# A change to a kernel

A Trainium2 kernel in Tile for eight cores. Each change is traced through the code before it is run; then its result is given, and at the end why.

## The reference

~~~python
import jax, jax.numpy as jnp
from jax import lax
import numpy as np
D_MODEL = 2048
BATCH = 1
SEQ = 256
DEPTH = 2
CHUNK = 64
RET_HEADS = 8
RET_HEAD_DIM = D_MODEL // 16
RET_WIDTH = RET_HEADS * RET_HEAD_DIM
LRU_WIDTH = D_MODEL // 2
LRU_GROUPS = 16
LRU_GROUP_DIM = LRU_WIDTH // LRU_GROUPS
CONV_W = 4
LRU_C = 8.0
MIX_WIDTH = RET_WIDTH + LRU_WIDTH
IN_WIDTH = 4 * RET_WIDTH + 2 * LRU_WIDTH
D_FF = ((8 * D_MODEL // 3 + 255) // 256) * 256
ROPE_BASE = 10000.0
EPS = 1e-6
kernel_name = "hybrid_retention_rglru_swiglu"
def _rmsnorm(x, g):
    xf = x.astype(jnp.float32)
    y = xf * lax.rsqrt(jnp.mean(xf * xf, axis=-1, keepdims=True) + EPS)
    return (y * g.astype(jnp.float32)).astype(x.dtype)
def _rotary(t, pos):
    dk = t.shape[-1]
    inv = 1.0 / (ROPE_BASE ** (jnp.arange(0, dk, 2, dtype=jnp.float32) / dk))
    ang = pos[:, None] * inv[None, :]
    cos = jnp.cos(ang)[None, :, None, :]
    sin = jnp.sin(ang)[None, :, None, :]
    t1, t2 = t[..., : dk // 2], t[..., dk // 2:]
    return jnp.concatenate([t1 * cos - t2 * sin, t1 * sin + t2 * cos], axis=-1)
def _retention(q, k, v, g, gn_g):
    B, T, _ = q.shape
    H, dk, C = RET_HEADS, RET_HEAD_DIM, CHUNK
    nc = T // C
    pos = jnp.arange(T, dtype=jnp.float32)
    q = _rotary(q.reshape(B, T, H, dk), pos)
    k = _rotary(k.reshape(B, T, H, dk), pos) * (dk ** -0.5)
    v = v.reshape(B, T, H, dk)
    qc = q.reshape(B, nc, C, H, dk)
    kc = k.reshape(B, nc, C, H, dk)
    vc = v.reshape(B, nc, C, H, dk)
    log_g = jnp.log1p(-jnp.exp2(-5.0 - jnp.arange(H, dtype=jnp.float32)))
    idx = jnp.arange(C, dtype=jnp.float32)
    dist = jnp.abs(idx[:, None] - idx[None, :])
    d_intra = jnp.exp(log_g[:, None, None] * dist)
    scores = jnp.einsum('bnahd,bnchd->bnhac', qc, kc) * d_intra
    o_intra = jnp.einsum('bnhac,bnche->bnahe', scores, vc)
    k_dec = jnp.exp(log_g[:, None] * (C - 1.0 - idx)[None, :])
    u = jnp.einsum('bnchd,hc,bnche->nbhde', kc, k_dec, vc)
    chunk_dec = jnp.exp(log_g * C)[None, :, None, None]
    def step(s, u_j):
        return chunk_dec * s + u_j, s
    _, s_in = lax.scan(step, jnp.zeros(u.shape[1:], u.dtype), u)
    q_dec = jnp.exp(log_g[:, None] * (idx + 1.0)[None, :])
    o_cross = jnp.einsum('bnahd,ha,nbhde->bnahe', qc, q_dec, s_in)
    o = (o_intra + o_cross).reshape(B, T, H, dk)
    mu = jnp.mean(o, axis=-1, keepdims=True)
    var = jnp.mean(jnp.square(o - mu), axis=-1, keepdims=True)
    on = ((o - mu) * lax.rsqrt(var + EPS)).reshape(B, T, RET_WIDTH) * gn_g
    return on * jax.nn.silu(g)
def _rg_lru_branch(xb, yb, conv_w, conv_b, wa, ba, wx, bx, lam, norm_g):
    B, T, W = xb.shape
    xp = jnp.pad(xb, ((0, 0), (CONV_W - 1, 0), (0, 0)))
    xc = conv_b + sum(xp[:, j:j + T] * conv_w[j] for j in range(CONV_W))
    xg = xc.reshape(B, T, LRU_GROUPS, LRU_GROUP_DIM)
    r = jax.nn.sigmoid(jnp.einsum('btgi,gij->btgj', xg, wa).reshape(B, T, W) + ba)
    i = jax.nn.sigmoid(jnp.einsum('btgi,gij->btgj', xg, wx).reshape(B, T, W) + bx)
    log_a = -LRU_C * r * jax.nn.softplus(-lam)
    a = jnp.exp(log_a)
    b = jnp.sqrt(-jnp.expm1(2.0 * log_a)) * (i * xc)
    def comb(left, right):
        a1, b1 = left
        a2, b2 = right
        return a1 * a2, a2 * b1 + b2
    _, h = lax.associative_scan(comb, (a, b), axis=1)
    y = h * jax.nn.gelu(yb)
    y = y * lax.rsqrt(jnp.mean(y * y, axis=-1, keepdims=True) + EPS)
    return y * norm_g
def setup_float32(seed: int = 0) -> dict:
    key = jax.random.key(0)
    ks = jax.random.split(key, 20)
    f32 = jnp.float32
    def nrm(k, shape, scale):
        return jax.random.normal(k, shape, f32) * scale
    def gain(k, shape):
        return 1.0 + 0.02 * jax.random.normal(k, shape, f32)
    u = jax.random.uniform(ks[13], (DEPTH, LRU_WIDTH), f32, 0.9, 0.999)
    a0 = u ** (1.0 / LRU_C)
    lam = jnp.log(a0) - jnp.log1p(-a0)
    return {
        "x": nrm(ks[0], (BATCH, SEQ, D_MODEL), 1.0),
        "norm1_g": gain(ks[1], (DEPTH, D_MODEL)),
        "w_in": nrm(ks[2], (DEPTH, D_MODEL, IN_WIDTH), D_MODEL ** -0.5),
        "ret_gn_g": gain(ks[3], (DEPTH, RET_WIDTH)),
        "lru_conv_w": nrm(ks[4], (DEPTH, CONV_W, LRU_WIDTH), CONV_W ** -0.5),
        "lru_conv_b": nrm(ks[5], (DEPTH, LRU_WIDTH), 0.01),
        "lru_wa": nrm(ks[6], (DEPTH, LRU_GROUPS, LRU_GROUP_DIM, LRU_GROUP_DIM), LRU_GROUP_DIM ** -0.5),
        "lru_ba": nrm(ks[7], (DEPTH, LRU_WIDTH), 0.01),
        "lru_wx": nrm(ks[8], (DEPTH, LRU_GROUPS, LRU_GROUP_DIM, LRU_GROUP_DIM), LRU_GROUP_DIM ** -0.5),
        "lru_bx": nrm(ks[9], (DEPTH, LRU_WIDTH), 0.01),
        "lru_lambda": lam,
        "lru_norm_g": gain(ks[10], (DEPTH, LRU_WIDTH)),
        "w_out": nrm(ks[11], (DEPTH, MIX_WIDTH, D_MODEL), MIX_WIDTH ** -0.5),
        "norm2_g": gain(ks[12], (DEPTH, D_MODEL)),
        "ffn_w_gate": nrm(ks[14], (DEPTH, D_MODEL, D_FF), D_MODEL ** -0.5),
        "ffn_w_up": nrm(ks[15], (DEPTH, D_MODEL, D_FF), D_MODEL ** -0.5),
        "ffn_w_down": nrm(ks[16], (DEPTH, D_FF, D_MODEL), D_FF ** -0.5),
        "final_g": gain(ks[17], (D_MODEL,)),
    }
def reference_float32(x, norm1_g, w_in, ret_gn_g, lru_conv_w, lru_conv_b, lru_wa, lru_ba,
              lru_wx, lru_bx, lru_lambda, lru_norm_g, w_out, norm2_g,
              ffn_w_gate, ffn_w_up, ffn_w_down, final_g):
    f32 = jnp.float32
    R, L = RET_WIDTH, LRU_WIDTH
    for l in range(DEPTH):
        h = _rmsnorm(x, norm1_g[l])
        p = (h @ w_in[l]).astype(f32)
        q, k, v, g, xb, yb = jnp.split(p, [R, 2 * R, 3 * R, 4 * R, 4 * R + L], axis=-1)
        o_ret = _retention(q, k, v, g, ret_gn_g[l].astype(f32))
        o_lru = _rg_lru_branch(xb, yb, lru_conv_w[l].astype(f32), lru_conv_b[l].astype(f32),
                               lru_wa[l].astype(f32), lru_ba[l].astype(f32),
                               lru_wx[l].astype(f32), lru_bx[l].astype(f32),
                               lru_lambda[l].astype(f32), lru_norm_g[l].astype(f32))
        mix = jnp.concatenate([o_ret, o_lru], axis=-1).astype(x.dtype)
        x = x + mix @ w_out[l]
        h = _rmsnorm(x, norm2_g[l])
        x = x + (jax.nn.silu(h @ ffn_w_gate[l]) * (h @ ffn_w_up[l])) @ ffn_w_down[l]
    return _rmsnorm(x, final_g)
_drawn_inputs = setup_float32
def setup_float32(seed=0):
    import zlib
    import numpy as np
    out = dict(_drawn_inputs(seed))
    spreads = {}
    factors = {'ret_gn_g': 5.821,
     'lru_ba': 21.531,
     'lru_bx': 8.0,
     'lru_norm_g': 3.199,
     'norm2_g': 3.268,
     'final_g': 7.986}
    for name, (base, spread) in spreads.items():
        noise = np.random.default_rng([zlib.crc32(name.encode()), seed]).standard_normal(out[name].shape)
        drawn = base * np.exp(spread * noise) if base else spread * noise
        out[name] = __import__('jax').numpy.asarray(drawn.astype(out[name].dtype))
    for name, factor in factors.items():
        out[name] = (out[name] * factor).astype(out[name].dtype)
    return out
def setup_inputs():
    return {k: jnp.asarray(v).astype(jnp.bfloat16) for k, v in setup_float32(0).items()}
def reference(**inputs):
    out = reference_float32(**{k: v.astype(jnp.float32) for k, v in inputs.items()})
    return jax.tree.map(lambda v: v.astype(jnp.bfloat16), out)
~~~

## The kernel

This version passes the check below. Parts that the changes do not touch are left out, as marked.

~~~python
import numpy as np
import concourse.bass as bass
from concourse import mybir
BF = mybir.dt.bfloat16
F32 = mybir.dt.float32
ALU = mybir.AluOpType
ACTF = mybir.ActivationFunctionType
EIGHT = ("core_a", "core_b", "hbm")
EPS = 1e-6
T, TH, D, NS = 256, 128, 2048, 16
FF = 704
def input_shard_spec():
    last2 = (None, EIGHT)
    return {
        "w_out": (None, None, EIGHT),
        "ffn_w_gate": (None, None, EIGHT),
        "ffn_w_up": (None, None, EIGHT),
        "ffn_w_down": (None, EIGHT, None),
        "ret_gn_g": last2,
        "lru_conv_w": (None, None, EIGHT),
        "lru_conv_b": last2,
        "lru_wa": (None, EIGHT, None, None),
# ... lines 23 to 47 left out
class Eng:
    def __init__(self, eng, key, order):
        self._e, self._k, self._o = eng, key, order
    def __getattr__(self, nm):
        f = getattr(self._e, nm)
        if nm in ("partition_id", "snap", "dma_start"):
            return f
        def call(*a, **k):
            self._o.op(self._k, nm, a, k)
            return f(*a, **k)
        return call
class Order:
    LAT = {"V": 0.127, "A": 0.14, "G": 0.1, "P": 0.2}
    def __init__(self, warm):
        self.now = 0.0
        self.at = {}
        self.chains = []
        self.warm = warm
        self.queue = []
        self.head = 0
        self.busy = 1.0
        self.landed = {}
        self.free = {"V": 0.0, "A": 0.0, "G": 0.0, "P": 0.0}
        self.ready = {}
        self.step = 0.0
    @staticmethod
    def cost(key, nm, out, aps, a, k):
        n = int(np.prod(out.shape[1:]))
        psum = any("ps" == x.tensor.name[:2] for x in aps)
        if key == "P":
            return n * 0.000521 * (4 if nm == "matmul" and aps[-1].dtype == F32 else 2 if aps[-1].dtype == F32 else 1)
        if nm == "bn_aggr" or nm == "memset":
            return 0.07
        if nm in ("bn_stats", "tensor_reduce", "tensor_tensor_scan"):
            n = int(np.prod(aps[1].shape[1:])) * (2 if nm == "tensor_tensor_scan" else 1)
        if key == "V":
            ptr = sum(hasattr(x, "tensor") for x in a[2:4]) if nm == "tensor_scalar" else 0
            if nm == "tensor_scalar" and not psum and ptr < 2:
                n /= 2
            return 0.069 + n / 960 + 0.06 * ptr * (n > 1)
        if key == "A":
            return (0.052 if psum else 0.094) + n / 1200 + 0.08 * sum(hasattr(k.get(x), "tensor") for x in ("bias", "scale"))
        return 0.1 + n * 0.0022 if n > 1 else 0.505
    def op(self, key, nm, a, k):
        aps = [x for x in (*a, *k.values()) if hasattr(x, "tensor")]
        if not aps:
            return
        out = aps[0]
        t = max([self.free[key]] + [self.ready.get(x.tensor.name, 0.0) for x in aps[1:]])
        if key == "P":
            t = max(t, self.now)
        e = t + self.cost(key, nm, out, aps, a, k)
        self.free[key] = e
        if key == "P":
            self.now = e
        outs = [out] + ([k["accum_out"]] if "accum_out" in k else [])
        for o in outs:
            self.ready[o.tensor.name] = e + self.LAT[key]
        self.step = max(self.step, e + self.LAT[key])
    def _next(self, busy, i):
        return max(busy, self.queue[i][0] + 1.2) + self.queue[i][1]
    def dma_to(self, t):
        while self.head < len(self.queue) and max(self.busy, self.queue[self.head][0] + 1.2) < t:
            self.busy = self._next(self.busy, self.head)
            self.landed[self.head] = self.busy + 1.75
            self.head += 1
    def sent(self, src, dst, dur):
        t = max(self.free["G"], self.ready.get(src.tensor.name, self.now)) + 0.45
        self.free["G"] = t
        self.dma_to(t + 1.2)
        self.busy = max(self.busy, t) + dur
        self.ready[dst.tensor.name] = self.busy + 0.35
        return self.busy + 0.35
    def arrival(self, i):
        self.dma_to(self.now)
        b = self.busy
        for k in range(self.head, i + 1):
            b = self._next(b, k)
            self.landed[k] = b + 1.75
        return self.landed[i]
    def until_landed(self, i):
        while self.arrival(i) > self.now:
            t = min([self.arrival(i)] + [self._wake(c) for c in self.chains])
            self.idle(t)
            self.due()
    def fire(self, ev, dt=0.0):
        self.at[ev] = self.step
    def fire_at(self, ev, t):
        self.at[ev] = t
    def spawn(self, gen, dt=0.0):
        self.chains.append([self.now + dt, gen, self.now + dt])
    def _wake(self, c):
        return max(c[2], self.at.get(c[0], 1e9)) if isinstance(c[0], str) else c[0]
    def due(self):
        while True:
            ready = [c for c in self.chains if self._wake(c) <= self.now]
            if not ready:
                return
            c = min(ready, key=self._wake)
            try:
                w = self._wake(c)
                self.step = w
                y = next(c[1])
                c[2] = self.step
                c[0] = y if isinstance(y, str) else self.step if y is None else max(w, self.now) + y
            except StopIteration:
                self.chains.remove(c)
    def until(self, ev):
        self.due()
        while self.at.get(ev, 1e9) > self.now:
            t = min([self.at.get(ev, 1e9)] + [self._wake(c) for c in self.chains])
            assert t < 1e8, ev
            self.idle(t)
            self.due()
    def idle(self, t):
        while t - self.now > 1.5:
            self.warm()
        self.now = max(t, self.now)
    def run(self, gen):
        for _ in gen:
            self.due()
    def drain(self):
        while self.chains:
            self.idle(max(self.now, min(self._wake(c) for c in self.chains)))
            self.due()
def kernel(tc, ins, outs):
    nc = tc.nc
    SP = nc.sync
    sch = Order(None)
    V, A, G, PE = (Eng(e, k, sch) for e, k in ((nc.vector, "V"), (nc.scalar, "A"), (nc.gpsimd, "G"), (nc.tensor, "P")))
# ... lines 178 to 183 left out
    AX = mybir.AxisListType
    I32 = mybir.dt.int32
    def bc(ap, n):
        return ap.unsqueeze(1).to_broadcast([ap.shape[0], n, ap.shape[1]])
    def bcl(ap, n):
        return ap.unsqueeze(2).to_broadcast([ap.shape[0], ap.shape[1], n])
# ... lines 190 to 197 left out
    ):
        def psum(shape, dt=F32, pool=pp):
            t = pool.tile([128, 512], F32, name="ps")
            n = int(np.prod(shape[1:]))
            ap = t[:]
            if dt != F32:
                ap = ap.bitcast(dt)
            ap = ap[: shape[0], :n]
            if len(shape) == 3:
                ap = ap.rearrange("p (a b) -> p a b", a=shape[1])
            return ap
        def cpsum(shape, dt=F32):
            return psum(shape, dt, pcp)
        def work(shape, dt, name, bufs=None):
            return sp.tile(shape, dt, name=name, **({"bufs": bufs} if bufs else {}))
        xbuf = [[xp.tile([128, 8, 128 + 2 * c], BF, name=f"xbuf{h}_{c}") for c in range(2)] for h in range(2)]
        rbuf = [xp.tile([128, 8, TH], BF, name=f"rbuf{h}") for h in range(2)]
        lbuf = [xp.tile([128, 8, 130], BF, name=f"lbuf{h}") for h in range(2)]
        pbuf = [xp.tile([128, 8, TH], BF, name=f"pbuf{h}") for h in range(2)]
        dbuf = [[xp.tile([128, 8, 128], BF, name=f"dbuf{h}_{c}") for c in range(2)] for h in range(2)]
        fbuf = [xp.tile([128, 8, 258], BF, name=f"fbuf{h}") for h in range(2)]
        psend = [xp.tile([128, 8, TH], BF, name=f"psend{h}") for h in range(2)]
        dsend = [xp.tile([128, 2, 8, 128], BF, name=f"dsend{h}") for h in range(2)]
        ot = xp.tile([128, 8, 256], BF, name="ot")
        win = [wp.tile([128, NS, 256], BF, name=f"win{j}") for j in range(3)]
        wout = wp.tile([128, NS, 256], BF, name="wout")
        ta = wp.tile([128, NS, 768], BF, name="wgu_a")
        tu = wp.tile([128, NS, 256], BF, name="wgu_u")
        tg = wp.tile([128, NS, 384], BF, name="wgu_g")
        FOFF = [0, 128, 320, 448, 576, 256]
        wdn = [wp.tile([128, D], BF, name=f"wdn{k}") for k in range(6)]
        hhq = [wp.tile([128, TH], BF, name=f"hhq{h}") for h in range(2)]
# ... lines 230 to 232 left out
        SYNC = mybir.DependencyInfo(mybir.DependencyClass.Sync, mybir.DependencyReason.DATA)
        stream = []
        DEPTH = 4
        keys = {}
        def load(out_ap, in_ap, key=None):
            i = SP.dma_start(out=out_ap, in_=in_ap)
            if len(stream) >= DEPTH:
                tc.add_manual_dep(i.ins, stream[-DEPTH].name, SYNC, reason="pace")
            stream.append(i.ins)
            n = 2 * int(np.prod(out_ap.shape)) * (1 if out_ap.dtype == BF else 2)
            keys[key] = len(sch.queue)
            sch.queue.append([sch.now, n / 331e3])
        shared = [t[:] for t in (*xbuf[0], *xbuf[1], *rbuf, *lbuf, *pbuf, *dbuf[0], *dbuf[1], *fbuf)]
        with tc.collective(replica_groups=[list(range(8))], shared_outs=shared, sems=34) as cc:
            sem_it = iter(cc.sems)
            def send(dst, src):
                sem = next(sem_it)
                inc = cc.remote_dma_broadcast_einops(dst, src, remote_sem=sem, repeat="R p f -> S p R f")
                cc.wait_inc(sem, inc, acquire=[dst])
                return sch.sent(src, dst, 8 * 2 * int(np.prod(src.shape)) / 360e3)
            def send_a2a(dst, src):
                sem = next(sem_it)
                inc = cc.remote_dma_broadcast_einops(dst, src, remote_sem=sem, rearrange="R P S F -> S P R F")
                cc.wait_inc(sem, inc, acquire=[dst])
                return sch.sent(src, dst, 2 * int(np.prod(src.shape)) / 360e3)
# ... lines 258 to 260 left out
            def load_x(h):
                for q in range(2):
                    load(xt[h][:, q * 1024 : (q + 1) * 1024], xv[:, h, q * 1024 : (q + 1) * 1024], f"x{h}")
            load_x(0)
            eye = cp.tile([128, 128], F32, name="eye")
            A.dma_start(out=eye[:], in_=eye_d[:, :])
            g1r = cp.tile([16, 128], BF, name="g1r")
            A.dma_start(out=g1r[:], in_=ins["norm1_g"][0].rearrange("(s p) -> s p", p=128))
            tiny = cp.tile([128, 1], F32, name="tiny")
# ... lines 270 to 280 left out
            rsl = {}
            for nm, e, p in (("v", V, pidv), ("g", G, pidg), ("a", A, pida)):
                rsl[nm] = [e.snap(((p >> 1) + (4 - j)) & 3) for j in range(3)]
            rv_, rg_, ra_ = rsl["v"], rsl["g"], rsl["a"]
            def load_win(l, j):
                W = ins["w_in"][l].rearrange("(s p) c -> p s c", p=128)
                for sl in S4:
                    load(win[j][:, sl], W[:, sl, bass.ds(wcol[j], 256)], f"win{l}{j}")
            def load_wout(l):
                W = ins["w_out"][l].rearrange("(s p) c -> p s c", p=128)
                for sl in S4:
                    load(wout[:, sl], W[:, sl], f"wout{l}")
            def load_gu(l, part):
                Wg = ins["ffn_w_gate"][l].rearrange("(s p) c -> p s c", p=128)
                Wu = ins["ffn_w_up"][l].rearrange("(s p) c -> p s c", p=128)
                for sl in S4 if part == 0 else S2:
                    if part == 0:
                        load(ta[:, sl, 0:320], Wg[:, sl, 0:320])
                        load(tu[:, sl], Wu[:, sl, 0:256], f"gu{l}0")
                    else:
                        load(tg[:, sl], Wg[:, sl, 320:704])
                        load(ta[:, sl, 320:768], Wu[:, sl, 256:704], f"gu{l}1")
            def load_dn(l):
                W = ins["ffn_w_down"][l]
                for q in range(2):
                    for k in range(6):
                        n = 128 if k < 5 else 64
                        load(wdn[k][0:n, q * 1024 : (q + 1) * 1024], W[FOFF[k] : FOFF[k] + n, q * 1024 : (q + 1) * 1024], f"dn{l}{q}")
            load_win(0, 0)
            load_win(0, 1)
            load_win(0, 2)
            rot = cp.tile([128, 2, T], F32, name="rot")
            load(rot[:], rot_d[:, :, :])
            load_x(1)
            dec = cp.tile([128, 2, 128], F32, name="dec")
            load(dec[:], dec_d[bass.ds(pid * 128, 128)])
            xo = cp.tile([128, 2, 256], BF, name="xo")
            load(xo[:], xv[:, :, bass.ds(pid * 256, 256)])
            load_wout(0)
            load_gu(0, 0)
            load_gu(0, 1)
            fg = cp.tile([128, 256], BF, name="fg")
            load(fg[:], ins["final_g"][:].partition_broadcast(128))
            eyeb = cp.tile([128, 128], BF, name="eyeb")
            V.tensor_copy(eyeb[:], eye[:])
            ones = cp.tile([128, 128], F32, name="ones")
            V.memset(ones[:], 1.0)
            mhalf = cp.tile([128, 1], F32, name="mhalf")
            V.memset(mhalf[:], -0.5)
            onec = cp.tile([128, 1], BF, name="onec")
            V.memset(onec[:], 1.0)
            g1c = cp.tile([128, 16], F32, name="g1c")
# ... lines 333 to 335 left out
            NR = 26
            prm = cp.tile([NR, 128], BF, name="prm")
            rows = {}
            nrow = 0
            def prow(nm, n, ap):
                nonlocal nrow
                G.dma_start(out=prm[nrow : nrow + n], in_=ap)
                rows[nm] = nrow
                nrow += n
            prow("cw", 8, ins["lru_conv_w"].rearrange("l j p -> (l j) p"))
# ... lines 346 to 353 left out
            wax = cp.tile([128, 2, 2, 128], BF, name="wax")
            G.memset(wax[:], 0.0)
            for j, nm in enumerate(("lru_wa", "lru_wx")):
                for g in range(2):
                    G.dma_start(
                        out=wax[g * 64 : (g + 1) * 64, :, j, g * 64 : (g + 1) * 64],
                        in_=ins[nm][:, g].rearrange("l i j -> i l j"),
                    )
            pcol = cp.tile([128, NR], F32, name="pcol")
            cbb = cp.tile([128, 2], BF, name="cbb")
            lf = cp.tile([128, 2], F32, name="lf")
            l1 = cp.tile([128, 2], F32, name="l1")
            ca = cp.tile([128, 2], F32, name="ca")
            cpos = cp.tile([128, 2], F32, name="cpos")
            c2a = cp.tile([128, 2], F32, name="c2a")
            hb_ = cp.tile([128, 4], F32, name="hb_")
            hgn = cp.tile([128, 2], F32, name="hgn")
            hng = cp.tile([128, 2], F32, name="hng")
            cwd = cp.tile([128, 2, 4, 128], BF, name="cwd")
            wg = cp.tile([128, 2, 2, 4, 128], BF, name="wg")
            def col(nm, i=0, n=1):
                r = rows[nm] + i
                return pcol[:, r : r + n]
            def late_consts():
# ... lines 378 to 397 left out
                V.tensor_scalar(hb_[:], hb_[:], 0.5, None, ALU.mult)
                V.tensor_scalar(l1[:], col("lam", 0, 2), -1.0, 0.0, ALU.mult, ALU.max)
                V.tensor_tensor(l1[:], l1[:], lf[:], ALU.add)
                V.tensor_scalar(ca[:], l1[:], -4.0, None, ALU.mult)
# ... lines 402 to 408 left out
            def warm():
                p = cpsum([128, 128])
                for _ in range(8):
                    PE.matmul(p, eyeb[:], eyeb[:], start=True, stop=True)
# ... lines 413 to 417 left out
            def rsqrt_vec(dst, src):
                xh = work([128, 1], F32, "nr_x")
                y = work([128, 1], F32, "nr_y")
                t = work([128, 1], F32, "nr_t")
                V.tensor_scalar(y[:].bitcast(I32), src.bitcast(I32), -0.5, float(0x5F3759DF), ALU.mult, ALU.add)
                V.tensor_scalar(xh[:], src, -0.5, None, ALU.mult)
                for i in range(3):
                    V.tensor_scalar(t[:], y[:], y[:], xh[:], ALU.mult, ALU.mult)
                    V.scalar_tensor_tensor(dst if i == 2 else y[:], t[:], 1.5, y[:], ALU.add, ALU.mult)
            def rsqrt_col(dst, src):
                G.tensor_tensor(dst, src, mhalf[:], ALU.pow)
            def row_of(h, rc, ev):
                dg = work([128, 128], F32, "dg", bufs=2)
                V.tensor_scalar(dg[:], eye[:], rc[:], None, ALU.mult)
                yield
                p = cpsum([128, 128])
                PE.matmul(p, ones[:], dg[:], start=True, stop=True)
                yield
                r = work([128, TH], F32, "rst", bufs=4)
                A.copy(r[:], p)
                rst[h] = r
                sch.fire(ev, 0.3)
            def col_of(buf):
                ss = work([128, 1], F32, "ss", bufs=2)
                rc = work([128, 1], F32, "rc", bufs=4)
                V.tensor_reduce(ss[:], buf, AX.XY, ALU.add)
                yield
                rsqrt_col(rc[:], ss[:])
                yield
                return rc
            def rstd_chain(h, ev):
                rc = yield from col_of(xbuf[h][1][:, :, 128:129])
                yield from row_of(h, rc, ev)
            def stat(dst, src):
                V.tensor_scalar(dst, src, EPS / 8, None, ALU.add)
            def load_x0(h):
# ... lines 454 to 466 left out
                yield
                yield from row_of(h, rc, f"r0{h}")
            def xT(l, h):
                if l == 0:
                    return [(s, x0T[h][:, s]) for s in range(NS)]
                return [(2 * r + c, xbuf[h][c][:, r, 0:TH]) for c in range(2) for r in range(8)]
            def stage_in(l, h):
                if l > 0:
                    sch.spawn(rstd_chain(h, f"r{l}{h}"), 0.7)
                for j in range(3):
                    if h == 0:
                        sch.until_landed(keys[f"win{l}{j}"] - 2)
                    p = psum([128, 2, TH])
                    for e in range(2):
                        for i, (s, xs) in enumerate(xT(l, h)):
                            PE.matmul(p[:, e], win[j][:, s, e * 128 : (e + 1) * 128], xs, start=i == 0, stop=i == NS - 1)
                            if i % 4 == 3:
                                yield
                    sch.spawn(in_evac(l, h, j, p), 0.25)
            def in_evac(l, h, j, p):
                yield f"r{l}{h}"
                V.tensor_tensor(psend[h][:, bass.ds(pslot[j], 2)], p, bc(rst[h][:], 2), ALU.mult)
                yield
                if j == 2:
                    sch.fire_at(f"p{l}{h}", send_a2a(pbuf[h][:], psend[h][:]))
                    sch.spawn(lru_chain(l, h))
                    sch.spawn(ret_chain(l, h))
            def slot(h, r, half, j):
                return pbuf[h][:, bass.ds(r[j] + half * 4, 1)].squeeze(1)
# ... lines 496 to 501 left out
            def lru_chain(l, h):
# ... lines 503 to 509 left out
                for i in range(3):
                    for j in range(4):
                        w = wg[:, l, i, j] if i < 2 else cwd[:, l, j]
                        PE.matmul(pg[:, i], w, xin[l][:, o0 + j : o0 + j + TH], start=j == 0, stop=j == 3)
                u = work([128, TH], F32, "u", bufs=2)
# ... lines 515 to 555 left out
                hs = work([128, TH], F32, "hs", bufs=2)
                init = 0.0 if h == 0 else hst[0][:, TH - 1 : TH]
                V.tensor_tensor_scan(hs[:], av[:], gx[:], init, ALU.mult, ALU.add)
                hst[h] = hs
# ... lines 560 to 575 left out
            def ret_chain(l, h):
# ... lines 577 to 579 left out
                tmp = []
                for i, (E, r) in enumerate(((V, rv_), (G, rg_))):
                    ra = work([128, TH], F32, f"ra{i}")
                    rb_ = work([128, TH], F32, f"rb{i}")
# ... lines 584 to 600 left out
                vS[h] = v
                for i, (E, ra, rb_) in enumerate(tmp):
                    E.tensor_tensor(qk[:, i], ra[:], rb_[:], ALU.add)
                kT[h] = qk
                yield
                nk = h + 1
                psc = cpsum([128, nk, TH])
                PE.matmul(psc[:, 0], qk[:, 1], qk[:, 0], start=True, stop=True)
                if h == 1:
                    PE.matmul(psc[:, 1], kT[0][:, 1], qk[:, 0], start=True, stop=True)
                yield
                sc = work([128, 2, TH], BF, "sc")
                V.tensor_tensor(sc[:, 0:nk], psc, dec[:, 0:nk], ALU.mult)
                yield
                po = cpsum([128, 128])
                PE.matmul(po, sc[:, 0], v[:], start=True, stop=h == 0)
                if h == 1:
                    PE.matmul(po, sc[:, 1], vS[0][:], start=False, stop=True)
                yield
                bs = work([128, 6], F32, "bs")
                mv = work([128, 2], F32, "mv")
                V.bn_stats(bs[:], po)
                yield
                V.bn_aggr(mv[:], bs[:])
                yield
                V.tensor_scalar(mv[:, 1:2], mv[:, 1:2], EPS, None, ALU.add)
                V.scalar_tensor_tensor(tg[:], tg[:], 1.0, gf[:], ALU.add, ALU.mult)
                yield
                rv = work([128, 1], F32, "rv", bufs=2)
                rsqrt_col(rv[:], mv[:, 1:2])
                yield
                on = work([128, 128], BF, "on")
                V.tensor_scalar(on[:], po, mv[:, 0:1], rv[:], ALU.subtract, ALU.mult)
                yield
                pt = cpsum([128, 128], BF)
                PE.transpose(pt, on[:], eyeb[:])
                yield
                pay = work([128, TH], BF, "rpay", bufs=2)
                V.scalar_tensor_tensor(pay[:], pt, hgn[:, l : l + 1], tg[:], ALU.mult, ALU.mult)
                yield
                t = send(rbuf[h][:], pay[:])
                sch.spawn(wo_base(l, h), t - sch.now)
            wop = [None, None]
            wot = [None, None]
            def wo_base(l, h):
                while sch.arrival(keys[f"wout{l}"]) > sch.now:
                    yield sch.arrival(keys[f"wout{l}"]) - sch.now + 0.01
                p = psum([128, 2, 256], pool=pwp)
                wop[h] = p
                for c in range(2):
                    cs = slice(c * 128, (c + 1) * 128)
                    if l == 0:
                        PE.matmul(p[:, 0, cs], eyeb[:], xo[:, h, cs], start=True, stop=False)
                    else:
                        PE.matmul(p[:, 0, cs], xfm[h][:, c], eye[:], start=True, stop=False)
                    for rr in range(8):
                        PE.matmul(p[:, 0, cs], rbuf[h][:, rr], wout[:, rr, cs], start=False, stop=rr == 7)
                yield
                t = work([128, 256], F32, "wot", bufs=2)
                A.copy(t[:], p[:, 0])
                wot[h] = t
                sch.fire(f"b{l}{h}", 0.3)
            def stage_wo(l, h):
                sch.spawn(wo_col(l, h))
                p = wop[h]
                for rr in range(8):
                    PE.matmul(p[:, 1], lbuf[h][:, rr, 0:TH], wout[:, 8 + rr], start=rr == 0, stop=rr == 7)
                    yield
                sch.spawn(wo_evac(l, h, p), 0.25)
            def wo_col(l, h):
                rcol[h] = yield from col_of(lbuf[h][:, :, 128:129])
                sch.fire(f"c{l}{h}")
            def wo_evac(l, h, p):
                yield f"b{l}{h}"
                yield f"c{l}{h}"
                xn = work([128, 256], F32, f"xtm{h}", bufs=1)
                xtm[h] = xn
                pays = [work([128, 128 + 2 * c], BF, f"xpay{c}", bufs=2) for c in range(2)]
                gc = col("n2", l * 2, 2)
                pts = []
                for c in range(2):
                    cs = slice(c * 128, (c + 1) * 128)
                    V.scalar_tensor_tensor(xn[:, cs], p[:, 1, cs], rcol[h][:], wot[h][:, cs], ALU.mult, ALU.add)
                    if c == 0:
                        yield
                        pt = cpsum([128, 128])
                        PE.transpose(pt, xn[:, cs], eye[:])
                        pts.append(pt)
                yield
                pt = cpsum([128, 128])
                PE.transpose(pt, xn[:, cs], eye[:])
                pts.append(pt)
                ss = work([128, 1], F32, "xss", bufs=2)
                jk = work([128, 256], F32, "xjk")
                V.tensor_scalar(pays[0][:], pts[0], gc[:, 0:1], None, ALU.mult)
                A.activation(jk[:], xn[:], ACTF.Square, scale=D**-0.5, accum_out=ss[:])
                V.memset(pays[1][:, 129:130], 0.0)
                yield
                send(xbuf[h][0][:], pays[0][:])
                A.activation(pays[1][:, 0:128], pts[1], ACTF.Copy, scale=gc[:, 1:2])
                stat(pays[1][:, 128:129], ss[:])
                yield
                sch.fire_at(f"y{l}{h}", send(xbuf[h][1][:], pays[1][:]) - 0.4)
            hh = [[None] * 3, [None] * 3]
            def stage_gu(l, h, gi):
                if gi == 0:
                    sch.spawn(rstd_chain(h, f"s{l}{h}"), 0.7)
                nt = 2 if gi < 2 else 1
                sch.until_landed(keys[f"gu{l}{min(gi, 1)}"] - 2)
                p = psum([128, 4, TH])
                xs_ = xT(1, h)
                def mm(o, wt, c):
                    for i, (s, xs) in enumerate(xs_):
                        PE.matmul(o, wt[:, s, c : c + 128], xs, start=i == 0, stop=i == NS - 1)
                        if i % 4 == 3:
                            yield
                for t in range(nt):
                    if gi == 0:
                        yield from mm(p[:, t], ta, t * 128)
                        yield from mm(p[:, nt + t], tu, t * 128)
                    else:
                        yield from mm(p[:, t], tg, ((gi - 1) * 2 + t) * 128)
                        yield from mm(p[:, nt + t], ta, 384 + ((gi - 1) * 2 + t) * 128)
                hv = work([128, 2, TH], BF, f"hh{gi}", bufs=2)
                hh[h][gi] = hv
                full = slice(0, 128)
                sch.spawn(glu(l, h, gi, p[:, 0:nt], p[:, nt : 2 * nt], hv, (full, slice(0, nt)), None), 0.25)
                if gi == 1:
                    p2 = psum([128, TH])
                    yield from mm(p2, ta, 256)
                    sch.spawn(glu(l, h, 3, p2[0:64], p2[64:128], hhq[h], slice(0, 64), 64), 0.25)
            def glu(l, h, gi, pg, pu, hv, ap, n):
                yield f"s{l}{h}"
                rb = rst[h][:]
                sh = [128, 2, TH] if n is None else [64, TH]
                sfx = "" if n is None else "q"
                gs = work(sh, BF, "gs" + sfx, bufs=2)
                th = work(sh, BF, "gth" + sfx, bufs=2)
                us = work(sh, BF, "us" + sfx, bufs=2)
                nt = pg.shape[1]
                V.tensor_tensor(gs[ap], pg, bc(rb, nt) if n is None else rb[0:64], ALU.mult)
                yield
                A.activation(th[ap], gs[ap], ACTF.Tanh, scale=0.5)
                V.tensor_tensor(us[ap], pu, bc(rb, nt) if n is None else rb[64:128], ALU.mult)
                yield
                V.scalar_tensor_tensor(gs[ap], th[ap], 1.0, gs[ap], ALU.add, ALU.mult)
                yield
                V.tensor_tensor(hv[ap], gs[ap], us[ap], ALU.mult)
                sch.fire(f"h{l}{h}{gi}", 0.35)
            def stage_dn(l, h, part):
                hs = [hh[h][0][:, 0], hh[h][0][:, 1], hh[h][1][:, 0], hh[h][1][:, 1], hh[h][2][:, 0], hhq[h][:]]
                for q in range(2):
                    sch.until_landed(keys[f"dn{l}{q}"] - 1)
                    p = psum([128, 512])
                    for i, k in enumerate((0, 1, 2, 3, 5, 4)):
                        w = wdn[k][:].rearrange("p (r c f) -> p r c f", r=8, c=2)[:, q * 4 : q * 4 + 4, part]
                        PE.matmul(p, hs[k], w, start=i == 0, stop=i == 5)
                        yield
                    sch.spawn(dn_evac(l, h, part, q, p), 0.25)
            def dn_evac(l, h, c, q, p):
                o = dsend[h][:, c, q * 4 : q * 4 + 4].rearrange("p r f -> p (r f)")
                A.activation(o, p, ACTF.Copy, scale=0.5)
                yield
                if q == 1:
                    t = send_a2a(dbuf[h][c][:], dsend[h][:, c])
                    sch.spawn(sum_part(l, h, c), t - sch.now)
            sump = [None, None]
            spay = {}
            def sum_part(l, h, c):
                if c == 0:
                    sump[h] = psum([128, 2, 128], pool=pwp)
                p = sump[h]
                xs = xtm[h][:, c * 128 : (c + 1) * 128]
                if l == 0:
                    PE.matmul(p[:, c], xs, eye[:], start=True, stop=False)
                else:
                    PE.matmul(p[:, c], eye[:], xs, start=True, stop=False)
                for rr in range(8):
                    if l == 0:
                        PE.matmul(p[:, c], dbuf[h][c][:, rr], eyeb[:], start=False, stop=rr == 7)
                    else:
                        PE.matmul(p[:, c], eyeb[:], dbuf[h][c][:, rr], start=False, stop=rr == 7)
                yield
                if l == 0:
                    gc = col("n1", 0, 2)
                    if c == 0:
                        spay["sq"] = work([128, 2, TH], BF, "sqx", bufs=2)
                        xfm[h] = work([128, 2, TH], F32, f"xfm{h}")
                    sq = spay["sq"]
                    pay = work([128, 128 + 2 * c], BF, f"xpay{c}", bufs=2)
                    A.activation(sq[:, c], p[:, c], ACTF.Square, scale=D**-0.5)
                    V.tensor_scalar(pay[:, 0:128], p[:, c], gc[:, c : c + 1], None, ALU.mult)
                    if c == 0:
                        yield
                        send(xbuf[h][0][:], pay[:])
                        V.tensor_copy(xfm[h][:, 0], p[:, 0])
                        return
                    V.memset(pay[:, 129:130], 0.0)
                    yield
                    pq = cpsum([128, 1])
                    for i in range(2):
                        PE.matmul(pq, sq[:, i], onec[:], start=i == 0, stop=i == 1)
                    yield
                    stat(pay[:, 128:129], pq)
                    yield
                    sch.fire_at(f"x{l + 1}{h}", send(xbuf[h][1][:], pay[:]) - 0.4)
                    V.tensor_copy(xfm[h][:, 1], p[:, 1])
                    return
                if c == 0:
                    spay[h] = (work([128, 258], BF, "fpay", bufs=2), work([128, 2], F32, "fss", bufs=2))
                pay, fss = spay[h]
                jk = work([128, 128], F32, "fjk")
                A.activation(jk[:], p[:, c], ACTF.Square, scale=D**-0.5, accum_out=fss[:, c : c + 1])
                V.tensor_tensor(pay[:, c * 128 : (c + 1) * 128], p[:, c], fg[:, c * 128 : (c + 1) * 128], ALU.mult)
                yield
                if c == 0:
                    return
                stat(pay[:, 256:257], fss[:, 0:1])
                V.tensor_copy(pay[:, 257:258], fss[:, 1:2])
                yield
                t = send(fbuf[h][:], pay[:])
                yield t - sch.now
                fs = yield from col_of(fbuf[h][:, :, 256:258])
                V.tensor_scalar(ot[:, 0:4], fbuf[h][:, 0:4, 0:256], fs[:], None, ALU.mult)
                A.activation(ot[:, 4:8], fbuf[h][:, 4:8, 0:256], ACTF.Copy, scale=fs[:])
                ov = out[0, h * TH : (h + 1) * TH].rearrange("p (r f) -> p r f", r=8)
                SP.dma_start(out=ov[:, 0:4], in_=ot[:, 0:4])
                A.dma_start(out=ov[:, 4:8], in_=ot[:, 4:8])
            plan = [
                ("in", 0, 0), ("in", 0, 1), ("wo", 0, 0), ("gu", 0, 0, 0), ("wo", 0, 1), ("gu", 0, 0, 1), ("gu", 0, 0, 2),
                ("gu", 0, 1, 0), ("dn", 0, 0, 0), ("dn", 0, 0, 1), ("gu", 0, 1, 1), ("in", 1, 0), ("gu", 0, 1, 2),
                ("dn", 0, 1, 0), ("dn", 0, 1, 1), ("wo", 1, 0), ("gu", 1, 0, 0), ("in", 1, 1), ("gu", 1, 0, 1),
                ("gu", 1, 0, 2), ("dn", 1, 0, 0), ("wo", 1, 1), ("dn", 1, 0, 1),
                ("gu", 1, 1, 0), ("gu", 1, 1, 1), ("gu", 1, 1, 2), ("dn", 1, 1, 0), ("dn", 1, 1, 1),
            ]
            fn = {"in": stage_in, "wo": stage_wo, "gu": stage_gu, "dn": stage_dn}
            with tc.manual_schedule(engines={mybir.EngineType.PE, mybir.EngineType.DVE, mybir.EngineType.Activation}):
                sch.now = 3.5
                V.memset(psend[0][:], 0.0)
                sch.spawn(load_x0(0))
                sch.spawn(late_consts(), 7.0)
                sch.spawn(load_x0(1), sch.arrival(keys["x1"]) - sch.now)
                for h in range(2):
                    G.memset(hhq[h][:], 0.0)
                G.memset(psend[1][:], 0.0)
                G.memset(wdn[5][64:128], 0.0)
                for st in plan:
                    nm, l, h = st[:3]
                    if nm == "dn":
                        for gi in (0, 1, 2, 3):
                            sch.until(f"h{l}{h}{gi}")
                    elif nm == "wo":
                        sch.until(f"b{l}{h}")
                        sch.until(f"m{l}{h}")
                    else:
                        sch.until(("y" if nm == "gu" else "x") + f"{l}{h}")
                    sch.run(fn[nm](*st[1:]))
                    if st == ("in", 0, 1):
                        load_dn(0)
                        for j in range(3):
                            load_win(1, j)
                    if st == ("wo", 0, 1):
                        load_wout(1)
                    if st == ("gu", 0, 1, 2):
                        load_gu(1, 0)
                        load_gu(1, 1)
                    if st == ("dn", 0, 1, 1):
                        load_dn(1)
                sch.drain()
~~~

## The check

Each version is built for the chip and then run in the instruction-level simulator with its race detector on. The run must end, and the outputs must be finite and agree with the reference within bounds. A version can fail by a data race, a semaphore race, a deadlock, NaN or inf, wrong values, a read of memory that it has not written, or a refusal by the build. The simulator fills memory that was never written with NaN and refuses most reads of bytes that still belong to an earlier tile. Tile gives a tile its slot at its first write; tiles of one tag take their slots in the order in which the code first writes them, while other ready work may be reordered; a deadlock over slots is found when the kernel is built. The race detector takes semaphore waits and drains, with what follows from them, as order. Queue order serves between TensorE's matmuls and transposes, except in the row-tile case below; on another engine it does not order a compute instruction's write after an earlier compute instruction's read, whatever the distance. It also counts as data races, when nothing orders them, two engines on one PSUM bank and 32-partition quadrant, reads included; two matmuls from different row tiles of one tiling mode into one bank and quadrant; and two Pool instructions in which different Q7 cores both read or both write the same 16 partitions, the cores being counted from each operand's start partition. A wait on an engine's compute instruction covers its earlier compute instructions. Most reads of SBUF or PSUM bytes last written under another tensor's name are refused, padding included.

## Change 1, to the kernel above

~~~diff
--- before.py
+++ after.py
@@ -660,13 +660,17 @@
                 A.copy(t[:], p[:, 0])
                 wot[h] = t
                 sch.fire(f"b{l}{h}", 0.3)
-            def stage_wo(l, h):
+                yield from wo_lru(l, h)
+            def wo_lru(l, h):
+                yield f"b{l}{h}"
+                yield f"m{l}{h}"
                 sch.spawn(wo_col(l, h))
                 p = wop[h]
                 for rr in range(8):
                     PE.matmul(p[:, 1], lbuf[h][:, rr, 0:TH], wout[:, 8 + rr], start=rr == 0, stop=rr == 7)
-                    yield
-                sch.spawn(wo_evac(l, h, p), 0.25)
+                sch.spawn(wo_evac(l, h, p), 0.2)
+                if (l, h) == (0, 1):
+                    load_wout(1)
             def wo_col(l, h):
                 rcol[h] = yield from col_of(lbuf[h][:, :, 128:129])
                 sch.fire(f"c{l}{h}")
@@ -826,14 +830,25 @@
                 ov = out[0, h * TH : (h + 1) * TH].rearrange("p (r f) -> p r f", r=8)
                 SP.dma_start(out=ov[:, 0:4], in_=ot[:, 0:4])
                 A.dma_start(out=ov[:, 4:8], in_=ot[:, 4:8])
-            plan = [
-                ("in", 0, 0), ("in", 0, 1), ("wo", 0, 0), ("gu", 0, 0, 0), ("wo", 0, 1), ("gu", 0, 0, 1), ("gu", 0, 0, 2),
-                ("gu", 0, 1, 0), ("dn", 0, 0, 0), ("dn", 0, 0, 1), ("gu", 0, 1, 1), ("in", 1, 0), ("gu", 0, 1, 2),
-                ("dn", 0, 1, 0), ("dn", 0, 1, 1), ("wo", 1, 0), ("gu", 1, 0, 0), ("in", 1, 1), ("gu", 1, 0, 1),
-                ("gu", 1, 0, 2), ("dn", 1, 0, 0), ("wo", 1, 1), ("dn", 1, 0, 1),
-                ("gu", 1, 1, 0), ("gu", 1, 1, 1), ("gu", 1, 1, 2), ("dn", 1, 1, 0), ("dn", 1, 1, 1),
-            ]
-            fn = {"in": stage_in, "wo": stage_wo, "gu": stage_gu, "dn": stage_dn}
+            plan = [("in", 1, 0), ("in", 1, 1)]
+            plan += [("gu", 0, 0, gi) for gi in range(3)] + [("dn", 0, 0, c) for c in range(2)]
+            plan += [("gu", 0, 1, gi) for gi in range(3)] + [("dn", 0, 1, c) for c in range(2)]
+            plan += [("gu", 1, 0, gi) for gi in range(3)] + [("gu", 1, 1, gi) for gi in range(3)]
+            plan += [("dn", 1, 0, c) for c in range(2)] + [("dn", 1, 1, c) for c in range(2)]
+            def start(st):
+                nm, l, h = st[:3]
+                if nm == "dn":
+                    if st[3] == 1 and ("dn", l, h, 0) in plan:
+                        return 1e9
+                    evs, key = [f"h{l}{h}{gi}" for gi in range(4)], f"dn{l}0"
+                elif nm == "gu":
+                    evs, key = [f"y{l}{h}"], f"gu{l}{min(st[3], 1)}"
+                else:
+                    evs, key = [f"x{l}{h}"], f"win{l}0"
+                if key not in keys:
+                    return 1e9
+                return max([sch.at.get(e, 1e9) for e in evs] + [sch.arrival(keys[key] - 2)])
+            fn = {"in": stage_in, "gu": stage_gu, "dn": stage_dn}
             with tc.manual_schedule(engines={mybir.EngineType.PE, mybir.EngineType.DVE, mybir.EngineType.Activation}):
                 sch.now = 3.5
                 V.memset(psend[0][:], 0.0)
@@ -844,26 +859,27 @@
                     G.memset(hhq[h][:], 0.0)
                 G.memset(psend[1][:], 0.0)
                 G.memset(wdn[5][64:128], 0.0)
-                for st in plan:
-                    nm, l, h = st[:3]
-                    if nm == "dn":
-                        for gi in (0, 1, 2, 3):
-                            sch.until(f"h{l}{h}{gi}")
-                    elif nm == "wo":
-                        sch.until(f"b{l}{h}")
-                        sch.until(f"m{l}{h}")
-                    else:
-                        sch.until(("y" if nm == "gu" else "x") + f"{l}{h}")
-                    sch.run(fn[nm](*st[1:]))
-                    if st == ("in", 0, 1):
-                        load_dn(0)
-                        for j in range(3):
-                            load_win(1, j)
-                    if st == ("wo", 0, 1):
-                        load_wout(1)
-                    if st == ("gu", 0, 1, 2):
-                        load_gu(1, 0)
-                        load_gu(1, 1)
-                    if st == ("dn", 0, 1, 1):
-                        load_dn(1)
+                for h in range(2):
+                    sch.until(f"x0{h}")
+                    sch.run(stage_in(0, h))
+                load_dn(0)
+                for j in range(3):
+                    load_win(1, j)
+                left = {("gu", 0, 0): 2, ("gu", 0, 1): 4, ("dn", 0, 0): 4}
+                while plan:
+                    sch.due()
+                    ts = [start(st) for st in plan]
+                    ok = [i for i, t in enumerate(ts) if t <= sch.now + 0.2]
+                    if not ok:
+                        t = min(ts + [sch._wake(c) for c in sch.chains])
+                        assert t < 1e8
+                        sch.idle(t)
+                        continue
+                    st = plan.pop(ok[0])
+                    sch.run(fn[st[0]](*st[1:]))
+                    if st[1] == 0:
+                        k = (st[0], 0, min(st[3], 1) if st[0] == "gu" else 0)
+                        left[k] -= 1
+                        if not left[k]:
+                            load_dn(1) if st[0] == "dn" else load_gu(1, k[2])
                 sch.drain()
~~~

### Trace

1. Hunks in order.
 - `stage_wo` is replaced by the chain `wo_lru`. It touches `wop[h]` (pool `pwp`), `lbuf[h]`, `wout`, events `b`, `m`, `c`, and now calls `load_wout(1)` itself.
 - The fixed `plan` loses its `wo` entries and its first `in` entries, and becomes a priority list. `start(st)` gives each stage's earliest time from events and weight landings.
 - The driver loop runs `in(0,0)` and `in(0,1)`, then repeatedly picks the lowest-index stage with time at most `sch.now + 0.2`.
 - Reloads move to counters: `left = {("gu",0,0): 2, ("gu",0,1): 4, ("dn",0,0): 4}`, calling `load_gu(1,0)`, `load_gu(1,1)` and `load_dn(1)`. These write `ta`, `tu`, `tg` and `wdn`.

2. Does `wo_lru` use `wop[h]` before it exists? It is reached by `yield from wo_lru(l, h)` after `wop[h] = p`, the group in `p[:, 0]` and the copy. It then yields on `b` and `m`. The second group writes `p[:, 1]`, columns 256 to 511 of the same bank, and its `start=rr == 0` comes after the first group has ended with `stop=rr == 7` in the last column half. The Trainium skill's PSUM page says a first matmul clears bits, not data, so `p[:, 0]` is unharmed, and it was already copied to `wot`. The bank is touched by ScalarE, PE and, in `wo_evac`, VectorE, but within one tile Tile orders them. This closes.

3. Can `load_wout(1)` overwrite `wout` before both halves have read it? Half 1 triggers it after its eight lru matmuls and after its own `wo_base`. Half 0's reads must be traced earlier. `in(0,0)` ends before `in(0,1)` begins, and half 0's chains are spawned a stage earlier, so `b00` and `m00` should come earlier. The event `m` is fired in left-out lines of `lru_chain`. Nothing printed reverses the order.

4. Are remote buffers overwritten early by another core? `xbuf[h]` is rewritten by `sum_part(0,h,c)`, which reads `dbuf[h][c]` from all cores. Each core sends that after `dn(0,h,c)`, which needs all four `h0h*` events and so the gu matmuls that read `xbuf[h]`. The next rewrite, in `wo_evac(1,h)`, waits `b1h`, hence `rbuf` from all cores, hence their `in(1,h)`. `lbuf`, `rbuf`, `pbuf` and `dbuf` follow the same per-half chain, and no link depended on the fixed order across halves.

5. Semaphore count: layer 0 per half has p, ret, lru, two x sends from wo, two a2a from dn and two x sends from sum, 9 in all (the lru send is in left-out lines). Layer 1 has 8, since `fbuf` is sent once. 2 × 17 = 34, matching `sems=34`. No send was added.

6. Cross-half state: `hst[0]`, `kT[0]` and `vS[0]` require half 0 before half 1 of the same layer. `in(0,0)` and `in(0,1)` are fixed. `("in",1,0)` precedes `("in",1,1)` in the list, and `x10` comes from `dn(0,0,*)`, which has priority over `dn(0,1,*)`. `dn` part 1 is blocked while part 0 is in the plan. The order holds.

7. Loop progress: when nothing is ready, every finite `ts` exceeds `now + 0.2` and every chain wake exceeds `now` after `due()`, so `idle(t)` moves time. A layer 1 stage whose key is missing gives 1e9 until the counter issues its load. Counts: gi 0 has 2 stages, gi 1 and 2 have 4 and dn has 4, so every counter reaches zero.

8. Slots: `pwp` holds at most one live tile per half, because sum(0,h) follows `wo_evac(0,h)` and wop(1,h) follows sum(0,h). `hh{gi}` has `bufs=2`, with gu(1,0,gi) first written after `dn(0,0,*)` has been traced. `xtm{h}` with `bufs=1` is rewritten only after `sum_part(0,h,1)`. The `pp` and `pcp` counts are left out; in_evac's and glu's rstd matmul is traced about 2 to 3 µs into a stage of 4 µs or more, so no new cycle is visible.

9. Now the reload counters. Which stages read the bytes that `load_gu(1,0)` writes? It writes `ta[:, sl, 0:320]` from `Wg[:, sl, 0:320]`, and `tu`. Readers for gi 0: `mm(p[:, t], ta, t * 128)` reads columns 0 to 255, and `tu` is read in full. Columns 256 to 319 are not read by gi 0. They are read here:
 `if gi == 1: p2 = psum([128, TH]); yield from mm(p2, ta, 256)`
 That is columns 256 to 383: the last 64 gate columns from part 0 and the first 64 up columns from part 1, split as `p2[0:64], p2[64:128]`.

10. Does the counter wait for gi 1? `k = (st[0], 0, min(st[3], 1) ...)` gives ("gu",0,0) for gi 0 only, with count 2. First trip: gu(0,0,0) leaves 1. Whenever gu(0,1,0) runs, the count is 0 and `load_gu(1, 0)` is traced. Its four loads write layer 1 gate weights to `ta[:, :, 0:320]`.

11. Could gu(0,1,1) be traced before gu(0,1,0)? Both need `y01`. Their keys are `gu00` and `gu01`, and the first was queued earlier and lands earlier. gu(0,1,0) has the lower index and `ok[0]` picks the lowest. So gu(0,1,1) always follows gu(0,1,0), and hence follows the reload. In the old code both `load_gu` calls came after `("gu", 0, 1, 2)`, the last reader.

12. What does gu(0,1,1) then get? Is it a race? Tile records the DMA write to `ta` and then the matmul read, so the read waits for the DMA: ordered, and finite. The data are `ffn_w_gate[1]` columns 256 to 319 where `ffn_w_gate[0]` is needed. Columns 320 to 383 are still layer 0, since `load_gu(1,1)` needs all four gi 1/2 stages. The names and bytes are written, so no unwritten read arises. The reload waits only for earlier reads, such as gu(0,0,1) if already traced, so no cycle forms.

13. Size of the error: for rows 128 to 255 of layer 0, 64 of 704 hidden units on every core use an unrelated gate. That is 9% of the units. Independent wrong products give roughly sqrt(2 × 0.09), about 0.4 of the FFN output's size. `norm2_g` is scaled by 3.268, which makes gate and up large, so the FFN term dominates the residual. `load_dn(1)` by contrast comes after all four dn(0,*,*), and `load_gu(1,1)` after gu(0,1,2), both sound.

14. Weighing: races, semaphores and slots show no fault in the printed lines, with `pp` and `pcp` sizes still unknown. The early overwrite of `ta` columns 256 to 319 is certain on every schedule that this loop can build. The forecast is a run that ends with finite outputs far from the reference in the second half of the sequence.

Verdict before the run: it gives wrong values (chance of passing: 3 in 100).

### Result

The version gave wrong values.

~~~text
AssertionError: relative error 3.028891e-01 > 2e-2
assert 0.3028890525206388 < 0.02
~~~

## Trying a fix

Steps 9 to 12 found it: `left` reloads `ta` columns 256 to 319 before gu(0,1,1) reads them. Step 13's 0.4 on half the rows gives about 0.3, as the error 3.028891e-01 against 2e-2. `load_gu(1, 0)` has to count gi 1 too.

~~~diff
--- before.py
+++ after.py
@@ -866,5 +866,5 @@
                 for j in range(3):
                     load_win(1, j)
-                left = {("gu", 0, 0): 2, ("gu", 0, 1): 4, ("dn", 0, 0): 4}
+                left = {("gu", 0, 0): 4, ("gu", 0, 1): 4, ("dn", 0, 0): 4}
                 while plan:
                     sch.due()
@@ -879,7 +879,9 @@
                     sch.run(fn[st[0]](*st[1:]))
                     if st[1] == 0:
-                        k = (st[0], 0, min(st[3], 1) if st[0] == "gu" else 0)
-                        left[k] -= 1
-                        if not left[k]:
-                            load_dn(1) if st[0] == "dn" else load_gu(1, k[2])
+                        for q in range(2) if st[0] == "gu" else (0,):
+                            if st[0] == "dn" or q <= st[3] <= q + 1:
+                                k = (st[0], 0, q)
+                                left[k] -= 1
+                                if not left[k]:
+                                    load_dn(1) if st[0] == "dn" else load_gu(1, q)
                 sch.drain()
~~~

Part 0 now counts gi 0 and gi 1 of both halves, part 1 gi 1 and gi 2, and dn its four stages, so each count of 4 reaches zero once and every reload follows its last layer 0 reader. The gu reloads keep the old order. Later modelled landings move, so slots of `pcp` or `pp`, whose counts are left out, could still form a cycle. The error's size fits this fault alone, which favours a pass. Chance of passing: 88 in 100.

The patched version passed the check.

The run bears out the miscounted `load_gu(1, 0)` and ended without a deadlock; the patched version was not run on a chip. The patch cures the fault and keeps the new driver. It gives up the earlier reload of `tu` and of `ta` columns 0 to 255, which gi 1 does not read. The two hunks form one repair, tested together. "The error's size fits this fault alone" is an estimate: the size agrees, but excludes nothing.

## Why change 1 failed

A reload must be traced after the last stage that still needs the old bytes it overwrites. The rule comes from the code: Tile orders a read after a write traced before it, so a reload traced too soon hands over the wrong layer's weights without a race. In the original kernel both `load_gu` calls followed `("gu", 0, 1, 2)`. A chip would be harmed too, since the program itself orders the wrong weights before the matmul.

The trace in hindsight. The forecast was right, by the true cause. Steps 9 to 11 decided it, and they hold: the split of columns 256 to 383, the count of 2, and gu(0,1,1) always following gu(0,1,0). Step 12 is too narrow in saying that the reload waits only for earlier reads: `load` also makes each DMA wait for the load `DEPTH` places before it (`reason="pace"`), which is earlier work too and forms no cycle. Step 13's size, recounted, is sqrt(2 × 0.091), or 0.43; with only half the rows wrong that gives about 0.30, which fits the message but proves nothing. Its claim that the FFN dominates was an estimate. Step 3 rested on `m` from left-out lines, step 8 on left-out pool sizes and guessed stage times, and step 10's "four loads" on the unprinted `S4`. The patched version keeps the new driver and `wo_lru`, so the doubts over `wout` and slots are settled for its schedule under this check.

To carry over. When weight reloads are moved from a fixed plan to per-stage counters, list for each reloaded column range every stage that reads it, and check that the counter includes them all. Here the odd-sized tail tile at `ta` column 256 straddles two load parts and is read by a stage that the counter for part 0 leaves out.
